# A change to a kernel

A Trainium2 kernel in raw Bass. Each change is traced through the code before it is run; then its result is given, and at the end why.

## The inputs

From the reference program:

~~~python
D_MODEL = 1024
BATCH = 1
SEQ = 512
DEPTH = 1
GRID_W = 64
PLE_DIM = 256
ATT_HEADS = 8
ATT_KV_HEADS = 2
HEAD_DIM = 128
Q_BLOCK = 128
ROPE_THETA = 10000.0
DN_HEADS = 8
DN_DK = 128
DN_DV = 128
CONV_K = 5
CHUNK = 64
EPS = 1e-6
ATT_W = ATT_HEADS * HEAD_DIM
KV_W = ATT_KV_HEADS * HEAD_DIM
DN_KW = DN_HEADS * DN_DK
DN_VW = DN_HEADS * DN_DV
IN_SIZES = (ATT_W, KV_W, KV_W, ATT_W,
            DN_KW, DN_KW, DN_VW, 2 * DN_HEADS, 2 * DN_HEADS, DN_VW,
            D_MODEL, D_MODEL)
IN_W = ATT_W + 2 * KV_W + ATT_W + 2 * DN_KW + DN_VW + 4 * DN_HEADS + DN_VW + 2 * D_MODEL
CTX_LEN = 256
GLA_HEADS = 4
GLA_DK = 64
GLA_DV = 128
GLA_WIDTH = GLA_HEADS * GLA_DV
GATE_RANK = 16
GATE_NORMALIZER = 16.0
POOL_WINDOWS = (2, 4, 8, 16)
POOL_GROUP = 128
POOL_WIDTH = POOL_GROUP * len(POOL_WINDOWS)
MIX_WIDTH = GLA_WIDTH + POOL_WIDTH
Q_COLS = GLA_HEADS * GLA_DK
K_COLS = GLA_HEADS * GLA_DK
V_COLS = GLA_WIDTH
G_COLS = GLA_WIDTH
A_COLS = 2 * GATE_RANK
OFF_K = Q_COLS
def setup_inputs(seed=0):
    out = dict(first_inputs(seed))
    for name, value in second_inputs(seed + 1).items():
        if name != "x":
            out[name + "_2"] = value
    return out
def setup_inputs(seed=0):
    import zlib
    import numpy as np
    out = dict(_drawn_inputs(seed))
    spreads = {}
    factors = {'q_norm': 7.639,
     'k_norm': 8.0,
     'ple_norm': 3.0,
     'norm1_g_2': 3.633,
     'b_decay_2': 3.991,
     'gla_norm_g_2': 23.201,
     'pool_scale_2': 15.747,
     'dn_norm': 5.037,
     'norm_post': 3.817,
     'norm2_g_2': 8.0}
    for name, (base, spread) in spreads.items():
        noise = np.random.default_rng([zlib.crc32(name.encode()), seed]).standard_normal(out[name].shape)
        drawn = base * np.exp(spread * noise) if base else spread * noise
        out[name] = __import__('jax').numpy.asarray(drawn.astype(out[name].dtype))
    for name, factor in factors.items():
        out[name] = (out[name] * factor).astype(out[name].dtype)
    return out
~~~

## The kernel

This version passes the check below. Parts that the changes do not touch are left out, as marked.

~~~python
from contextlib import ExitStack
import numpy as np
import concourse.bass as bass
from concourse import mybir
F32 = mybir.dt.float32
U32 = mybir.dt.uint32
ALU = mybir.AluOpType
ACT = mybir.ActivationFunctionType
AXX = mybir.AxisListType.X
P = 128
SEQ, DM = 512, 1024
NT = SEQ // P
KC = DM // P
EPS = 1e-6
HD = 128
NH, NKV = 8, 2
# ... lines 17 to 21 left out
NTC = CTX // P
CH2 = 64
H2, DK2, DV2 = 4, 64, 128
# ... lines 25 to 30 stand in the diff
WC = 256
NW = 2
LEVELS = 7
C_ID, C_ONE, C_LE, C_GE = 0, 128, 256, 384
C_LV = 512
C_BLE = C_LV + 2 * LEVELS * P
# ... lines 37 to 43 stand in the diff
    i = np.arange(P)
    p, f = i[:, None], i[None, :]
    c = np.zeros((P, C_N), np.float32)
# ... lines 47 to 58 left out
    c[:, C_BGT:C_BGT + P] = same & (p > f)
    c[:, C_BLT:C_BLT + P] = same & (p < f)
    c[:, C_EPS] = EPS
# ... lines 62 to 67 stand in the diff
    ang = np.concatenate([(t // GRID_W).astype(np.float32)[:, None] * inv,
                          (t % GRID_W).astype(np.float32)[:, None] * inv], axis=1)
    rope = np.stack([np.cos(ang), np.sin(ang)], axis=1).astype(np.float32)
# ... lines 71 to 84 left out
class Lane:
    def __init__(self, eng, chain):
        self.eng, self.chain = eng, chain
        self.raised, self.followed = {}, {}
        self.i, self.per, self.at = None, {}, None
    def value(self, table, sem):
        n = table[sem]
        if self.i is None or not self.per.get((id(table), sem), 0):
            return n
        return self.i * self.per[(id(table), sem)] + n
    def did(self, ins, sem=None, also=()):
        sem = self.chain if sem is None else sem
        ins.then_inc(sem, 1)
        self.raised[sem] = self.raised.get(sem, 0) + 1
        self.eng.wait_ge(sem, self.value(self.raised, sem))
        for s in also:
            self.raise_(s)
    def raise_(self, sem, n=1):
        self.raised[sem] = self.raised.get(sem, 0) + n
        self.eng.sem_inc(sem, n)
    def need(self, sem, n=1):
        self.followed[sem] = self.followed.get(sem, 0) + n
        self.eng.wait_ge(sem, self.value(self.followed, sem))
    def enter(self, i, raised, followed):
        self.i = i
        self.per = {}
        for s, n in raised.items():
            self.raised.setdefault(s, 0)
            self.per[(id(self.raised), s)] = n
        for s, n in followed.items():
            self.followed.setdefault(s, 0)
            self.per[(id(self.followed), s)] = n
        self.at = (dict(self.raised), dict(self.followed))
    def leave(self, turns):
        for table, before in ((self.raised, self.at[0]), (self.followed, self.at[1])):
            for s in table:
                per = self.per.get((id(table), s), 0)
                assert table[s] - before.get(s, 0) == per, (s, table[s] - before.get(s, 0), per)
                table[s] = before.get(s, 0) + turns * per
        self.i, self.per = None, {}
def build(nc, a, out, dumps):
    ctx = ExitStack()
    with ctx:
# ... lines 128 to 131 left out
        const = sb("const", C_N)
        ident = const[:, C_ID:C_ID + P]
        ones = const[:, C_ONE:C_ONE + P]
# ... lines 135 to 144 left out
        mod = sb("mod", 48, 2)
# ... lines 146 to 148 left out
        gain = sb("gain", 3 * KC)
        gpar = sb("gpar", 3, 16)
        kcol = sb("kcol", 2, 4)
        ARENA = 44100
        arena = sb("arena", ARENA)
        top = [0]
        def at(off, *shape):
            n = int(np.prod(shape))
            assert off + n <= ARENA, (off, n)
            top[0] = off + n
            v = arena[:, off:off + n]
            if len(shape) == 1:
                return v
            names = "abcde"[:len(shape)]
            return v.rearrange(f"p ({' '.join(names)}) -> p {' '.join(names)}",
                               **{k: s for k, s in zip(names[1:], shape[1:])})
        K = 256
        hT = at(0, KC, SEQ)
        mixT = at(16 * K, KC, SEQ)
        B = 32 * K
# ... lines 169 to 185 left out
        vtok = at(B + 48 * K, NT, NH, HD)
        oacc = at(B + 64 * K, NT, NH, HD)
        state = at(B + 80 * K, 2, NH, HD)
        gbuf = at(top[0], 8, NT, 16)
# ... lines 190 to 207 left out
        xn = at(B + 16 * K, NT, DM)
# ... lines 209 to 236 left out
        kb = at(8 * K, 2, 2, SEQ)
        sprev = at(16 * K, 2, 2, 8, P)
        scm = at(G, 4, SEQ)
# ... lines 240 to 272 stand in the diff
        for k in range(NW):
            s["ld_w", k] = sem(f"ld_w{k}")
        for k in range(2):
            s["ld_win", k] = sem(f"ld_win{k}")
            s["ld_wout", k] = sem(f"ld_wout{k}")
# ... lines 278 to 309 left out
            stream(("wo2", b), a["w_out_2"][0], b * WC, WC)
        def slot_view(n):
            _, _, kc, m = weights[n]
# ... lines 313 to 318 stand in the diff
        def tile_of(d, st):
            return st if d == 0 else NT - 1 - st
        def hcols(d, hg):
            return slice(d * 8 + hg * 4, d * 8 + hg * 4 + 4)
        def spread(v, n=P):
            return v.unsqueeze(2).broadcast_to([P, v.shape[1], n])
        def over(v, m):
            return v.unsqueeze(1).broadcast_to([P, m, v.shape[1]])
        def by4(v):
            return v.rearrange("p (h n) -> p h n", h=4)
# ... lines 329 to 345 left out
        def _(sp):
            issued = [0]
            def load(dst, src, name):
                sp.dma_start(dst, src).then_inc(s[name], 16)
            def stream_to(key):
                while True:
                    n = issued[0]
                    k, src, _, _ = weights[n]
                    if n >= NW:
                        sp.wait_ge(s["w_used"], n - NW + 1)
                    sp.dma_start(slot_view(n), src).then_inc(s["ld_w", n % NW], 16)
# ... lines 357 to 359 left out
            def rows(dst, row, src, n):
                sp.dma_start(dst[row:row + n, :], src.rearrange("(r n) -> r n", n=P)).then_inc(s["ld_vecs"], 16)
# ... lines 362 to 381 left out
            sp.wait_ge(s["phase"], 4 * 3)
# ... lines 383 to 388 left out
            sp.wait_ge(s["phase"], 4 * 4)
# ... lines 390 to 394 left out
            for g in range(2):
                sp.dma_start(pm[:, g, :, :], a["c_pool"][:, g, :, :]).then_inc(s["ld_pm", g], 16)
            stream_to(("p2", 1))
            for g in range(2, 4):
                sp.wait_ge(s["pool_used"], g - 1)
                sp.dma_start(pm[:, g % 2, :, :], a["c_pool"][:, g, :, :]).then_inc(s["ld_pm", g % 2], 16)
            stream_to(("wo2", 3))
            sp.wait_ge(s["phase"], 4 * 6)
# ... lines 403 to 418 stand in the diff
            for name, ap in dumps:
                sp.dma_start(name, ap).then_inc(s["ld_out"], 16)
            sp.wait_ge(s["ld_out"], 16 * (NT + len(dumps)))
        @block.tensor
        def _(pe):
# ... lines 424 to 427 left out
            mm, tr = nc.tensor.matmul, nc.tensor.transpose
            def bank(r):
                n = jobs[r]
                if n >= 4:
                    pe.wait_ge(s["free_" + r], n - 3)
                jobs[r] += 1
                return banks[r][:, n % 4, :]
# ... lines 435 to 440 left out
            def used(n=1):
                for _ in range(n):
                    pe.drain().then_inc(s["w_used"], 1)
# ... lines 444 to 446 left out
            def product(o, pairs):
                for n, (l, r) in enumerate(pairs):
                    m = mm(o, l, r, start=(n == 0), stop=(n == len(pairs) - 1))
                return m
# ... lines 451 to 463 left out
            pe.wait_ge(s["ld_const"], 16)
            pe.wait_ge(s["ld_vecs"], 160)
# ... lines 466 to 488 left out
            for i in range(NH * NT + 1):
                h, t = divmod(i, NT)
                if i < NH * NT:
                    o = bank("s")
                    mm(o, qkT[:, h, t * P:(t + 1) * P], qkT[:, NH + h // (NH // NKV), :], start=True,
                       stop=True).then_inc(s["full_s"], 1)
                if i >= 1:
# ... lines 496 to 499 left out
                    if t == NT - 1:
# ... lines 501 to 503 left out
                        product(o, [(atok[:, k, kv:kv + HD], pT[:, h % 2, k, :]) for k in range(NT)])\
                            .then_inc(s["full_v"], 1)
# ... lines 506 to 524 left out
            m.then_inc(s["full_v"], 1)
            for j in range(24 + 1):
# ... lines 527 to 532 left out
                if j > 16:
                    pe.wait_ge(s["silu_ready"], j)
                    turn("s", [cst[:, (j - 1) % 2, t * P:(t + 1) * P] for t in range(NT)])
            for j in range(16 + 2):
                if j < 16:
                    L.need(s["sq_ready"])
                    o = bank("s")
                    mm(o, ones, cst[:, j % 2, :], start=True, stop=True).then_inc(s["full_s"], 1)
                if j >= 2 + 8:
                    pe.wait_ge(s["norm_ready"], j - 1)
# ... lines 543 to 545 left out
            def ada_slot():
# ... lines 547 to 553 left out
                m.then_inc(s["full_s"], 1)
                used()
                ada[0] += 1
            for n, (st, hg) in enumerate(PAIRS):
# ... lines 558 to 589 left out
                for d in range(2):
                    L.need(s["kbe_ready", d])
                    L.need(s["tt_ready", d])
# ... lines 593 to 599 stand in the diff
                    four("v", lambda h: [(g[C_TT][:, h, :], g[C_VB][:, h, :])] +
                         ([(g[C_Z][:, h, :], state[:, d, hg * 4 + h, :])] if st else []))
                for d in range(2):
# ... lines 603 to 635 left out
            pe.wait_ge(s["ld_p"], 16)
# ... lines 637 to 703 left out
            for g in range(4 + 1):
                if g < 4:
                    pe.wait_ge(s["ld_pm", g % 2], 16 * (g // 2 + 1))
                    o = bank("v")
                    product(o, [(p2[:, k, g * P:(g + 1) * P], pm[:, g % 2, k, :]) for k in range(NT)])\
                        .then_inc(s["full_v"], 1)
                    pe.drain().then_inc(s["pool_used"], 1)
                if g >= 1:
                    L.need(s["mT_ready"])
                    o = bank("s")
                    mm(o, wpool[:, g - 1, :], pmT[:, (g - 1) % 2, :], start=True, stop=True)\
                        .then_inc(s["full_s"], 1)
            phase(5)
            L.need(s["a2_ready"], 4)
            for t in range(NT + NTC):
# ... lines 719 to 724 left out
                m.then_inc(s["full_s"], 1)
            L.need(s["la_ready"], NT + NTC)
            for d in range(2):
                for m2 in range(2):
# ... lines 729 to 732 left out
                    m.then_inc(s["full_s"], 1)
# ... lines 734 to 736 left out
                    m.then_inc(s["full_s"], 1)
            for t in range(NT + NTC):
# ... lines 739 to 742 left out
                m.then_inc(s["full_s"], 1)
            L.need(s["kst_ready"], NT + NTC)
            L.need(s["k2_ready"])
            for n in range(12):
                for d in range(2):
# ... lines 748 to 753 left out
                    m.then_inc(s["full_v"], 1)
            L.need(s["qb_ready"], 4)
            L.need(s["sprev_ready"])
            for h in range(H2):
                m2, hp = h // 2, slice((h % 2) * 64, (h % 2) * 64 + 64)
                for d in range(2):
# ... lines 760 to 763 left out
                    m.then_inc(s["full_v"], 1)
# ... lines 765 to 775 left out
                m.then_inc(s["full_s"], 1)
                L.need(s["sq2_ready"])
                o = bank("s")
                mm(o, ones, eb[:, h % 2, :], start=True, stop=True).then_inc(s["full_s"], 1)
            L.need(s["cat_ready"], 8)
            for c0 in (0, 4):
# ... lines 782 to 785 left out
                m.then_inc(s["full_v"], 1)
# ... lines 787 to 797 left out
            pe.wait_ge(s["ld_wrt"], 32)
            for t in range(NT):
                token_tile("v", wrt, t, h3T, 0, 36)
            for c0 in (0, 4):
                o = bank("v")
                for c in range(4):
# ... lines 804 to 812 stand in the diff
                    nv[0] += 1
                    pe.wait_ge(s["free_v"], i * VJ + (v0 + k - 3))
                    return psv[:, (v0 + k) % 4, :]
                def sbank():
                    k = ns[0]
# ... lines 818 to 837 stand in the diff
            L = Lane(act, s["chain_s"])
            seen = [0]
            A = nc.scalar.activation
            def full():
                L.need(s["full_s"])
                seen[0] += 1
                return pss[:, (seen[0] - 1) % 4, :]
# ... lines 845 to 853 left out
            def phase(n):
                act.sem_inc(s["phase"])
# ... lines 856 to 871 left out
            for i in range(NH * NT):
                L.need(s["negmax_ready"])
                b = full()
                if i >= 2:
                    act.wait_ge(s["pT_ready"], i - 1)
# ... lines 877 to 879 left out
            def gate(tmp, func):
                n = ntmp[0]
                ntmp[0] += 1
                if n >= 2:
                    act.wait_ge(s["tmp_used"], n - 1)
# ... lines 885 to 890 left out
            act.wait_ge(s["ld_gpar"], 32)
# ... lines 892 to 905 left out
            for j in range(16 + 3):
# ... lines 907 to 909 left out
                if 1 <= j <= 16:
                    n = j - 1
                    if n >= 2:
                        act.wait_ge(s["norm_ready"], n - 1)
# ... lines 914 to 925 left out
            for n, (st, hg) in enumerate(PAIRS):
                for d in range(2):
                    g = grp[d]
# ... lines 929 to 935 stand in the diff
                for d in range(2):
                    g = grp[d]
                    L.need(s["x_ready", d])
# ... lines 939 to 980 left out
            for t in range(NT + NTC):
                b = full()
                if t >= 2:
                    act.wait_ge(s["la_ready"], t - 1)
# ... lines 985 to 988 left out
            for n in range(4):
                d, m2 = divmod(n, 2)
                b = full()
                if n >= 2:
                    act.wait_ge(s["qb_ready"], n - 1)
# ... lines 994 to 1003 left out
            for h in range(H2):
                b = full()
                if h >= 2:
                    act.wait_ge(s["o2_ready"], h - 1)
# ... lines 1008 to 1013 left out
            for t in range(NT):
                L.need(s["lg_ready"])
                L.did(A(rtr[:, 7, 0:4], lg[:, 0:4], ACT.Exp, bias=rtr[:, 8, 0:1], accum_out=rtr[:, 8, 1:2]),
                      s["lexp_ready"])
# ... lines 1018 to 1030 stand in the diff
            L = Lane(pool, s["chain_p"])
            TT = nc.gpsimd.tensor_tensor
            def phase(n):
                pool.sem_inc(s["phase"])
# ... lines 1035 to 1038 left out
            for n, (st, hg) in enumerate(PAIRS):
                H4 = slice(hg * 4, hg * 4 + 4)
                for d in range(2):
# ... lines 1042 to 1049 stand in the diff
                    g = grp[d]
                    L.need(s["l_ready", d])
                    for k in range(2):
                        lv = const[:, C_LV + (d * LEVELS + k) * P:C_LV + (d * LEVELS + k + 1) * P]
                        L.did(TT(g[C_C0 + k], g[C_D1], over(lv, 4), ALU.mult), s["c_ready", d])
                for k in range(2, LEVELS):
                    for d in range(2):
# ... lines 1057 to 1061 left out
                        lv = const[:, C_LV + (d * LEVELS + k) * P:C_LV + (d * LEVELS + k + 1) * P]
                        L.did(TT(g[C_C0 + k % 2], g[C_D1], over(lv, 4), ALU.mult), s["c_ready", d])
                        if k == 2:
# ... lines 1065 to 1071 stand in the diff
                            L.need(s["e_ready", d])
                            L.need(s["glast_ready", d])
                            L.did(TT(g[C_E], g[C_E], qT[:, H4, t * P:(t + 1) * P], ALU.mult), s["qg_ready", d])
                for d in range(2):
                    L.need(s["zz_ready", d], 2)
            phase(3)
# ... lines 1078 to 1083 stand in the diff
            seen = [0]
            V = nc.vector
            def full():
                L.need(s["full_v"])
                seen[0] += 1
                return psv[:, (seen[0] - 1) % 4, :]
            def phase(n):
                dve.sem_inc(s["phase"])
# ... lines 1092 to 1095 left out
                L.did(V.tensor_scalar(v, v, 1.0 / n, EPS, ALU.mult, ALU.add), s["rs_in"])
                L.need(s["rs_out"])
                L.did(V.reciprocal(v, v))
            def mul(o, x, y, *sig):
                L.did(V.tensor_tensor(o, x, y, ALU.mult), *sig)
            def add(o, x, y, *sig):
                L.did(V.tensor_tensor(o, x, y, ALU.add), *sig)
# ... lines 1103 to 1113 left out
            for t in range(NT):
                if t == 0:
                    dve.wait_ge(s["ld_x"], 64)
# ... lines 1117 to 1125 left out
                L.did(V.tensor_copy(gb[:, t, :], b[:, 0:32]), s["free_v"])
            dve.wait_ge(s["ld_rope"], 16)
            dve.wait_ge(s["ld_qkn"], 32)
            for t in range(NT):
                dve.wait_ge(s["atok_ready"], 17 + t)
# ... lines 1131 to 1147 left out
            for i in range(NH * NT + 1):
                if i < NH * NT:
                    dve.wait_ge(s["full_s"], S_ATT + i + 1)
# ... lines 1151 to 1153 left out
                if i >= 1:
# ... lines 1155 to 1161 left out
                    if h >= 2 and t == 0:
                        dve.wait_ge(s["oT_ready"], h - 1)
                    L.did(V.tensor_copy(pT[:, h % 2, :, t * P:(t + 1) * P], by4(b)), s["pT_ready"], [s["free_v"]])
                    if t == NT - 1:
                        b = full()
                        L.did(V.tensor_copy(oT[:, h, :], b), s["oT_ready"], [s["free_v"]])
# ... lines 1168 to 1179 left out
            dve.wait_ge(s["ld_gpar"], 32)
# ... lines 1181 to 1188 left out
            L.did(V.tensor_copy(gz[1], b[:, 0:64].rearrange("p (t n) -> p t n", t=NT)), s["gG_ready"],
                  [s["free_v"]])
            L.need(s["ga_ready"])
            mul(gz[4], gz[3], gz[2])
            for j in range(24):
                b = full()
                if j >= 2:
                    dve.wait_ge(s["silu_ready"], j - 1)
# ... lines 1197 to 1205 left out
            for j in range(16):
# ... lines 1207 to 1209 left out
                v = qT[:, j, :] if j < 8 else kT[:, j - 8, :]
                mul(v, v, r, s["norm_ready"])
            phase(2)
# ... lines 1213 to 1219 stand in the diff
                    L.did(V.tensor_scalar(g[C_D1], x, 0.0, None, ALU.max))
                    L.did(V.tensor_scalar(x, x, 0.0, None, ALU.min), s["x_ready", d])
                for d in range(2):
                    g, t = grp[d], tile_of(d, st)
                    L.need(s["d1_ready", d])
                    b = full()
                    mul(g[C_D1], by4(b), g[C_D1], s["free_v"])
# ... lines 1227 to 1233 stand in the diff
                    g = grp[d]
                    L.need(s["c_ready", d])
                    b = full()
                    L.did(V.tensor_tensor(g[C_T], over(ident, 4), g[C_C0], ALU.subtract))
                    L.did(V.tensor_tensor(g[C_TT], over(ident, 4), by4(b), ALU.subtract), s["tt_ready", d],
                          [s["free_v"], s["t_ready", d]])
# ... lines 1240 to 1246 left out
                        L.did(V.tensor_tensor(g[C_TT], g[C_TT], by4(b), ALU.subtract), s["tt_ready", d],
                              [s["free_v"]] * (2 if k < LEVELS - 1 else 1))
                for d in range(2):
                    b = full()
                    L.did(V.tensor_copy(grp[d][C_VN], by4(b)), s["vn_ready", d], [s["free_v"]])
# ... lines 1252 to 1256 left out
                        L.did(V.tensor_copy(o, by4(b)), s["free_v"])
# ... lines 1258 to 1302 left out
            dve.wait_ge(s["ld_rows"], 32)
            dve.wait_ge(s["ld_res"], 64)
# ... lines 1305 to 1308 left out
                    L.did(V.tensor_copy(x1T[:, c0:c0 + 4, t * P:(t + 1) * P], by4(b)), s["x1T_ready"],
                          [s["free_v"]])
# ... lines 1311 to 1340 left out
                    L.did(V.tensor_copy(v2[:, t, b2 * 256:(b2 + 1) * 256], b[:, 0:256]), s["free_v"])
# ... lines 1342 to 1344 left out
                    L.did(V.tensor_copy(a2T[0:RANK, d, c0:c0 + n], b[0:RANK, 0:n]), s["a2_ready"], [s["free_v"]])
# ... lines 1346 to 1348 left out
                    L.did(V.tensor_copy(p2[:, t, b2 * 256:(b2 + 1) * 256], b[:, 0:256]), s["p2_ready"],
                          [s["free_v"]])
            for g in range(4):
                b = full()
                if g >= 2:
                    dve.wait_ge(s["cat_ready"], g - 1)
                L.did(V.tensor_copy(pmT[:, g % 2, :], b), s["mT_ready"], [s["free_v"]])
# ... lines 1356 to 1359 left out
                L.did(V.scalar_tensor_tensor(y, z, -1.0, z, ALU.mult, ALU.max), s["absz_ready"])
# ... lines 1361 to 1401 left out
                L.did(V.tensor_copy(gtrow[:, c0:c0 + 512], b), s["free_v"])
# ... lines 1403 to 1417 left out
            iota = const[:, C_IOTA:C_IOTA + NE]
            R = [rtr[:, k, :] for k in range(10)]
            L.did(V.memset(R[0][:, 0:8], -1e30))
            for t in range(NT):
                b = full()
                L.did(V.tensor_copy(lg, b[:, 0:36]), s["free_v"])
# ... lines 1424 to 1438 left out
                L.did(V.tensor_tensor(R[8][:, 2:3], R[1][:, 9:10], R[1][:, 8:9], ALU.subtract), s["lg_ready"])
                L.need(s["lexp_ready"])
                L.did(V.tensor_scalar(R[8][:, 3:4], R[8][:, 2:3], 1.0, None, ALU.add))
# ... lines 1442 to 1476 stand in the diff
                squares(x3[:, t, :], ss[:, t:t + 1], jr)
            inv_root(ss[:, 0:NT], DM)
            dve.wait_ge(s["ld_rowf"], 16)
# ... lines 1480 to 1496 left out
~~~

## The check

Each version is built for the chip and then run in the instruction-level simulator with its race detector on. The run must end, and the outputs must be finite and agree with the reference within bounds. A version can fail by a data race, a semaphore race, a deadlock, NaN or inf, wrong values, a read of memory that it has not written, or a refusal by the build. The simulator fills memory that was never written with NaN and refuses most reads of bytes that still belong to an earlier tile.

## Change 1, to the kernel above

~~~diff
--- before.py
+++ after.py
@@ -25,6 +25,10 @@
 RANK = 16
 WINDOWS = (2, 4, 8, 16)
 NE, NG, EPG, DE = 32, 4, 8, 256
+CAP = 64
+ROUNDS = SEQ // CAP
+SLOTS = ROUNDS * NE * CAP
+XPT = 4
 O_AQ, O_AK, O_AV, O_AZ = 0, 1024, 1280, 1536
 O_DQ, O_DB, O_DZ, O_GA, O_GD = 2560, 5632, 5664, 6688, 7712
 O2_Q, O2_K, O2_V, O2_G, O2_A, O2_P = 0, 256, 512, 1024, 1536, 1568
@@ -37,7 +41,9 @@
 C_BGE, C_BGT, C_BLT = C_BLE + P, C_BLE + 2 * P, C_BLE + 3 * P
 C_EPS = C_BLE + 4 * P
 C_IOTA = C_EPS + 4
-C_N = C_IOTA + 32
+C_TOK = C_IOTA + 32
+C_LT = C_TOK + NT
+C_N = C_LT + P
 V_PRE, V_DN, V_N1, V_N2, V_GLA, V_PS, V_BADA, V_C, V_CC = 0, 8, 9, 17, 25, 26, 30, 78, 86
 V_N = 94
 def shape_constants():
@@ -62,6 +68,8 @@
     c[:, C_EPS + 1] = HD * EPS
     c[:, C_EPS + 2] = 1.0
     c[:, C_IOTA:C_IOTA + 32] = np.arange(32)
+    c[:, C_TOK:C_TOK + NT] = p + P * np.arange(NT)
+    c[:, C_LT:C_LT + P] = p < f
     nf = HD // 4
     inv = (np.float32(ROPE_THETA) ** (-np.arange(nf, dtype=np.float32) / np.float32(nf))).astype(np.float32)
     t = np.arange(SEQ)
@@ -240,33 +248,59 @@
         x3 = x1
         yacc = xn
         h3T = h2T
-        hid = at(16 * K, 2, 2, SEQ)
-        sil = at(24 * K, 4, SEQ)
         rowf = at(B, DM)
         rowg = at(B + 4 * K, DM)
         wrt = at(B + 8 * K, KC, 36)
-        gcol = at(B + 12 * K, 2, NT)
+        xg = at(16 * K, 2, DM)
+        xe = at(24 * K, 2, KC, CAP)
+        sil = at(28 * K, 2, 2 * CAP)
+        hid = at(29 * K, 2, 2 * CAP)
+        yb = at(0, 2, DM)
         win = at(B + 48 * K, 2, KC, 2 * DE)
         wout = at(top[0], 2, 2, DM)
-        gates = at(top[0], NT, NE)
         rtr = at(top[0], 10, NE)
         lg = at(top[0], 36)
         jr = at(top[0], DM)
+        pick = at(top[0], NT, 2, NE)
+        picked = at(top[0], NT, NE)
+        place = at(top[0], NT, NE)
+        ewt = at(top[0], NT, 2)
+        eid = at(top[0], NT, 2)
+        slot_f = at(top[0], NT, 2)
+        slot_u = at(top[0], 2 * NT).bitcast(U32)
+        tmax = at(top[0], 16)
+        turns_u = at(top[0], 2).bitcast(U32)
+        table = at(top[0], 2, CAP)
+        index = at(top[0], ROUNDS * NE + 4).bitcast(U32)
+        icol = at(top[0], 2).bitcast(U32)
+        zero = at(top[0], P)
+        ygat = at(top[0], 2, NT, DM)
+        back_f = at(top[0], ROUNDS, 2 * NT)
+        back_u = at(top[0], ROUNDS, 2 * NT).bitcast(U32)
+        bcol = at(top[0], 2 * NT).bitcast(U32)
+        tround = at(top[0], NT, 2)
+        def scratch(name, *shape):
+            return nc.dram_tensor(name, list(shape), F32, kind="Internal").ap()
+        xn_dram = scratch("xn_dram", SEQ, DM)
+        table_dram = scratch("table_dram", SLOTS, 1)
+        y_dram = scratch("y_dram", NE * CAP + 1, DM)
+        y_store = y_dram[0:NE * CAP, :].rearrange("(i q c) n -> i q c n", q=XPT, c=CAP)
         psv = ctx.enter_context(nc.psum_tensor("psv", [P, 4, 512], F32))
         pss = ctx.enter_context(nc.psum_tensor("pss", [P, 4, 512], F32))
-        names = """chain_v chain_s chain_p phase full_v free_v full_s free_s w_used
-            ld_const ld_vecs ld_x ld_rope ld_qkn ld_gpar ld_res ld_p ld_rows ld_ctx ld_small ld_rowf ld_wrt
-            cols_ready xn_ready hT_ready rs_in rs_out atok_ready rope_ready qkT_ready negmax_ready
-            probs_ready probsn_ready pT_ready oT_ready tmp_ready tmp_used oz_ready
-            ga_ready ga_step gg_ready gG_ready conv_ready silu_ready vtok_ready sq_ready rt_ready norm_ready ktok_ready
-            on_ready onT_ready dz_ready mixT_ready mo_ready x1_ready x1T_ready pinT_ready sg_ready x2_ready
-            mod_ready h2_ready hc_ready p2_ready mT_ready k2_ready a2_ready z_ready absz_ready lz_ready la_ready
-            bexp_ready qb_ready kexp_ready kst_ready sprev_ready sc_ready o2_ready sq2_ready rt2_ready cat_ready
-            x3_ready h3_ready lg_ready lexp_ready ld_out moe_used sil_ready sil_free hid_ready y_ready out_ready
-            pool_used""".split()
+        names = """chain_v chain_s chain_p phase full_v free_v full_s free_s w_used ld_const ld_vecs ld_x ld_rope
+            ld_qkn ld_gpar ld_res ld_p ld_rows ld_ctx ld_small ld_rowf ld_wrt cols_ready xn_ready hT_ready
+            rs_in rs_out atok_ready rope_ready qkT_ready negmax_ready probs_ready probsn_ready pT_ready
+            oT_ready tmp_ready tmp_used oz_ready ga_ready ga_step gg_ready gG_ready conv_ready silu_ready
+            vtok_ready sq_ready rt_ready norm_ready ktok_ready on_ready dz_ready mixT_ready mo_ready
+            x1_ready x1T_ready pinT_ready sg_ready x2_ready mod_ready h2_ready hc_ready p2_ready mT_ready
+            k2_ready a2_ready z_ready absz_ready lz_ready la_ready bexp_ready qb_ready kexp_ready kst_ready
+            sprev_ready sc_ready o2_ready sq2_ready rt2_ready cat_ready x3_ready h3_ready lg_ready
+            lexp_ready ld_out moe_used sil_ready hid_ready out_ready picked_ready icol_ready bcol_ready combined yacc_ready xn_saved table_zeroed
+            slots_ready scattered table_loaded index_ready xg_k0 xg_k1 xe_ready y1_ready st_y0 st_y1
+            ygat_ready turns_ready sil_used pool_used""".split()
         s = {n: sem(n) for n in names}
-        for n in ("r_copied e_ready glast_ready x_ready d1_ready d2_ready l_ready kcol_ready at_pre at_ready "
-                  "c_ready t_ready tt_ready zz_ready vb_ready kbe_ready kdec_ready qg_ready nwt_ready vn_ready "
+        for n in ("e_ready glast_ready x_ready d1_ready d2_ready l_ready at_pre at_ready "
+                  "c_ready t_ready tt_ready zz_ready kbe_ready kdec_ready qg_ready nwt_ready vn_ready "
                   "group_done").split():
             for d in range(2):
                 s[n, d] = sem(f"{n}{d}")
@@ -313,6 +347,10 @@
             return wslot[:, n % NW, 0:kc * m].rearrange("p (c n) -> p c n", c=kc)
         win_src = a["w_expert_in_2"][0].rearrange("(i k) (c p) n -> i k p c n", k=2, p=P)
         wout_src = a["w_expert_out_2"][0].rearrange("(i k) (c p) n -> i k p c n", k=2, p=P)
+        win_next, wout_next = win_src[1:NE // 2], wout_src[1:NE // 2]
+        def rounds_of(eng):
+            eng.wait_ge(s["turns_ready"], 1)
+            return eng.value_load(turns_u[0:1, 0:1], min_val=1, max_val=ROUNDS)
         S_ATT = 2 + 24 + 12
         PAIRS = [(st, hg) for st in range(NT) for hg in range(2)]
         C_X, C_D1, C_E, C_C0, C_C1, C_T, C_TT, C_Z, C_VB, C_KBE, C_KDEC, C_VN = range(12)
@@ -403,16 +441,29 @@
             load(wrt[:, :, 0:4], a["w_router_group_2"][0].rearrange("(c p) n -> p c n", p=P), "ld_wrt")
             load(wrt[:, :, 4:36], a["w_router_expert_2"][0].rearrange("(c p) n -> p c n", p=P), "ld_wrt")
             load(rowf, a["final_norm_g_2"].rearrange("(a n) -> a n", a=1).partition_broadcast(P), "ld_rowf")
+            for t in range(NT):
+                sp.wait_ge(s["x3_ready"], t + 1)
+                load(xn_dram[t * P:(t + 1) * P, :], xn[:, t, :], "xn_saved")
+            sp.wait_ge(s["slots_ready"], 1)
+            load(table_dram.rearrange("(p n) o -> p (n o)", p=P), zero, "table_zeroed")
+            load(y_dram[NE * CAP:, :].rearrange("o (p n) -> (o p) n", p=KC), zero[0:KC, :], "table_zeroed")
             for k in range(2):
                 sp.dma_start(win[:, k, :, :], win_src[0, k]).then_inc(s["ld_win", k], 16)
                 sp.dma_start(wout[:, k, :, :], wout_src[0, k]).then_inc(s["ld_wout", k], 16)
-            win_next = win_src[1:NE // 2]
-            wout_next = wout_src[1:NE // 2]
-            with sp.Fori(0, NE // 2 - 1) as i:
-                for k in range(2):
-                    sp.wait_ge(s["moe_used"], i * 2 + (k + 1))
-                    sp.dma_start(win[:, k, :, :], win_next[i, k]).then_inc(s["ld_win", k], 16)
-                    sp.dma_start(wout[:, k, :, :], wout_next[i, k]).then_inc(s["ld_wout", k], 16)
+            sp.wait_ge(s["scattered"], 16 * 2 * NT)
+            load(table, table_dram.rearrange("(b p n) o -> p b (n o)", b=2, p=P), "table_loaded")
+            rounds = rounds_of(sp)
+            with sp.Fori(0, rounds) as r:
+                with sp.Fori(0, NE // 2 - 1) as i:
+                    for k in range(2):
+                        sp.wait_ge(s["moe_used"], r * NE + i * 2 + (k + 1))
+                        sp.dma_start(win[:, k, :, :], win_next[i, k]).then_inc(s["ld_win", k], 16)
+                        sp.dma_start(wout[:, k, :, :], wout_next[i, k]).then_inc(s["ld_wout", k], 16)
+                with sp.If(r + 1 < rounds):
+                    for k in range(2):
+                        sp.wait_ge(s["moe_used"], r * NE + (NE - 1 + k))
+                        sp.dma_start(win[:, k, :, :], win_src[0, k]).then_inc(s["ld_win", k], 16)
+                        sp.dma_start(wout[:, k, :, :], wout_src[0, k]).then_inc(s["ld_wout", k], 16)
             for t in range(NT):
                 sp.wait_ge(s["out_ready"], t + 1)
                 sp.dma_start(out[0, t * P:(t + 1) * P, :], x3[:, t, :]).then_inc(s["ld_out"], 16)
@@ -593,7 +644,6 @@
                     four("s", lambda h: [(grp[d][C_KBE][:, h, :], grp[d][C_TT][:, h, :])])
                 for d in range(2):
                     g = grp[d]
-                    L.need(s["vb_ready", d])
                     L.need(s["nwt_ready", d])
                     if st:
                         pe.wait_ge(s["group_done", d], n - 1)
@@ -804,9 +854,27 @@
                     m = mm(o[:, c * P:(c + 1) * P], mod[:, 40 + c0 + c, 0:1].broadcast_to([P, P]), ident,
                            start=True, stop=True)
                 m.then_inc(s["full_v"], 1)
+            L.need(s["picked_ready"], NT)
+            for t in range(NT):
+                o = bank("v")
+                product(o[:, 0:NE], [(ones, picked[:, q, :]) for q in range(t)] +
+                        [(const[:, C_LT:C_LT + P], picked[:, t, :])]).then_inc(s["full_v"], 1)
+            o = bank("v")
+            product(o[:, 0:NE], [(ones, picked[:, q, :]) for q in range(NT)]).then_inc(s["full_v"], 1)
+            pe.wait_ge(s["table_loaded"], 16)
+            turn_slots = bank("v")
+            for k in range(2):
+                m = tr(turn_slots[0:CAP, k * P:(k + 1) * P], table[:, k, :], ident)
+            m.then_inc(s["full_v"], 1)
+            pe.wait_ge(s["xg_k0"], 16)
+            o = bank("v")
+            for c in range(KC):
+                m = tr(o[:, c * CAP:(c + 1) * CAP], xg[0:CAP, 0, c * P:(c + 1) * P], ident[0:CAP, 0:CAP])
+            m.then_inc(s["full_v"], 1)
             v0, s0 = jobs["v"], jobs["s"]
-            VJ, SJ = 20, 4
-            with pe.Fori(0, NE // 2) as i:
+            VJ, SJ = 3 * XPT, 2 * XPT
+            rounds = rounds_of(pe)
+            with pe.Fori(0, rounds * (NE // XPT)) as i:
                 nv, ns = [0], [0]
                 def vbank():
                     k = nv[0]
@@ -818,20 +886,28 @@
                     ns[0] += 1
                     pe.wait_ge(s["free_s"], i * SJ + (s0 + k - 3))
                     return pss[:, (s0 + k) % 4, :]
-                for k in range(2):
-                    pe.wait_ge(s["ld_win", k], i * 16 + 16)
-                    for j in range(2):
-                        for get, full, c0 in ((sbank, "full_s", 0), (vbank, "full_v", DE)):
-                            o = get()
-                            product(o, [(win[:, k, c, c0 + j * P:c0 + (j + 1) * P], h3T[:, c, :])
-                                        for c in range(KC)]).then_inc(s[full], 1)
-                    pe.wait_ge(s["hid_ready"], i * 4 + (2 * k + 2))
-                    pe.wait_ge(s["ld_wout", k], i * 16 + 16)
-                    for t in range(NT):
-                        for c0 in (0, 512):
-                            o = vbank()
-                            product(o, [(hid[:, k, c, t * P:(t + 1) * P], wout[:, k, c, c0:c0 + 512])
-                                        for c in range(2)]).then_inc(s["full_v"], 1)
+                for q in range(XPT):
+                    k = q % 2
+                    nth = i * (XPT // 2) + (q // 2 + 1)
+                    pe.wait_ge(s["ld_win", k], nth * 16)
+                    pe.wait_ge(s["xe_ready"], i * XPT + (q + 1))
+                    pe.wait_ge(s[f"xg_k{1 - k}"], nth * 16 if k == 0 else nth * 16 + 16)
+                    a_bank, u_bank, turn_bank = sbank(), vbank(), vbank()
+                    for o, full, c0 in ((a_bank, "full_s", 0), (u_bank, "full_v", DE)):
+                        for j in range(2):
+                            m = product(o[:, j * CAP:(j + 1) * CAP],
+                                        [(win[:, k, c, c0 + j * P:c0 + (j + 1) * P], xe[:, k, c, :])
+                                         for c in range(KC)])
+                        m.then_inc(s[full], 1)
+                    for c in range(KC):
+                        m = tr(turn_bank[:, c * CAP:(c + 1) * CAP], xg[0:CAP, 1 - k, c * P:(c + 1) * P],
+                               ident[0:CAP, 0:CAP])
+                    m.then_inc(s["full_v"], 1)
+                    pe.wait_ge(s["hid_ready"], i * XPT + (q + 1))
+                    pe.wait_ge(s["ld_wout", k], nth * 16)
+                    for get, full, c0 in ((sbank, "full_s", 0), (vbank, "full_v", 512)):
+                        product(get()[0:CAP, :], [(hid[:, k, c * CAP:(c + 1) * CAP], wout[:, k, c, c0:c0 + 512])
+                                                  for c in range(2)]).then_inc(s[full], 1)
                     pe.drain().then_inc(s["moe_used"], 1)
         @block.scalar
         def _(act):
@@ -929,7 +1005,7 @@
                     if n:
                         L.need(s["group_done", d])
                     b = full()
-                    L.did(A(g[C_X], by4(b), ACT.Copy), s["r_copied", d])
+                    L.did(A(g[C_X], by4(b), ACT.Copy))
                     L.did(A(g[C_E], by4(b), ACT.Exp), s["e_ready", d], [s["free_s"]])
                     last = P - 1 if d == 0 else 0
                     L.did(A(glast[:, d, :], g[C_E][:, :, last], ACT.Copy), s["glast_ready", d])
@@ -1018,13 +1094,28 @@
                 L.need(s["lg_ready"])
                 L.did(A(rtr[:, 8, 2:3], rtr[:, 8, 2:3], ACT.Exp), s["lexp_ready"])
             q0 = seen[0]
-            with act.Fori(0, NE // 2) as i:
-                L.enter(i, {s["sil_ready"]: 4, s["free_s"]: 4}, {s["full_s"]: 4, s["sil_free"]: 4})
-                for n in range(4):
-                    L.need(s["full_s"])
-                    L.need(s["sil_free"])
-                    L.did(A(sil[:, n, :], pss[:, (q0 + n) % 4, :], ACT.Silu), s["sil_ready"], [s["free_s"]])
-                L.leave(NE // 2)
+            act.sem_inc(s["st_y0"], 16)
+            act.sem_inc(s["st_y1"], 16)
+            rounds = rounds_of(act)
+            with act.Fori(0, rounds) as r:
+                act.wait_ge(s["combined"], r + 1)
+                with act.Fori(0, NE // XPT) as ir:
+                    i = r * (NE // XPT) + ir
+                    L.enter(i, {s["sil_ready"]: XPT, s["free_s"]: 2 * XPT, s["chain_s"]: XPT},
+                            {s["full_s"]: 2 * XPT, s["sil_used"]: XPT, s["y1_ready"]: XPT})
+                    for q in range(XPT):
+                        k = q % 2
+                        L.need(s["full_s"])
+                        L.need(s["sil_used"])
+                        L.did(A(sil[:, k, :], pss[:, (q0 + 2 * q) % 4, 0:2 * CAP], ACT.Silu), s["sil_ready"],
+                              [s["free_s"]])
+                        L.need(s["full_s"])
+                        act.wait_ge(s[f"st_y{k}"], (i * (XPT // 2) + (q // 2 + 1)) * 16)
+                        L.did(A(yb[0:CAP, k, 0:512], pss[0:CAP, (q0 + 2 * q + 1) % 4, :], ACT.Copy), None,
+                              [s["free_s"]])
+                        L.need(s["y1_ready"])
+                        act.dma_start(y_store[ir, q], yb[0:CAP, k, :]).then_inc(s[f"st_y{k}"], 16)
+                    L.leave(0)
             root(ss[:, 0:NT])
         @block.gpsimd
         def _(pool):
@@ -1042,8 +1133,7 @@
                     g, t = grp[d], tile_of(d, st)
                     if n:
                         L.need(s["group_done", d])
-                    L.did(TT(g[C_VB], vtok[:, t, H4, :], spread(gbuf[:, 3, t, hcols(d, hg)]), ALU.mult),
-                          s["vb_ready", d])
+                    L.did(TT(g[C_VB], vtok[:, t, H4, :], spread(gbuf[:, 3, t, hcols(d, hg)]), ALU.mult))
                     L.did(TT(g[C_KBE], ktok[:, t, H4, :], spread(gbuf[:, 4, t, hcols(d, hg)]), ALU.mult),
                           s["kbe_ready", d])
                 for d in range(2):
@@ -1065,7 +1155,6 @@
                             L.need(s["at_pre", d])
                             L.did(TT(g[C_X], g[C_X], over(tri[d], 4), ALU.mult), s["at_ready", d])
                         if k == 3:
-                            L.need(s["kcol_ready", d])
                             L.did(TT(g[C_KDEC], ktok[:, t, H4, :], spread(kcol[:, d, :]), ALU.mult),
                                   s["kdec_ready", d])
                         if k == 4:
@@ -1078,6 +1167,48 @@
             phase(4)
             phase(5)
             phase(6)
+            pool.wait_ge(s["xn_saved"], 16 * NT)
+            pool.wait_ge(s["table_zeroed"], 32)
+            for t in range(NT):
+                for k in range(2):
+                    nc.gpsimd.indirect_dma_start(
+                        table_dram, bass.IndirectOffsetOnAxis(slot_u[:, 2 * t + k:2 * t + k + 1], 0),
+                        const[:, C_TOK + t:C_TOK + t + 1], None).then_inc(s["scattered"], 16)
+            def gather(k):
+                nc.gpsimd.indirect_dma_start(
+                    xg[0:CAP, k, :], None, xn_dram, bass.IndirectOffsetOnAxis(icol[0:CAP, k:k + 1], 0))\
+                    .then_inc(s[f"xg_k{k}"], 16)
+            L.need(s["index_ready"])
+            for k in range(2):
+                L.did(nc.gpsimd.tensor_copy(icol[0:CAP, k:k + 1], index[0:CAP, k:k + 1]))
+                gather(k)
+            rounds = rounds_of(pool)
+            with pool.Fori(0, rounds) as r:
+                with pool.Fori(0, NE // XPT) as ir:
+                    i = r * (NE // XPT) + ir
+                    for q in range(XPT):
+                        k = q % 2
+                        pool.wait_ge(s["xe_ready"], i * XPT + (q + 1))
+                        nc.gpsimd.tensor_copy(icol[0:CAP, k:k + 1], index[0:CAP, bass.ds(i * XPT + (q + 2), 1)])\
+                            .then_inc(s["icol_ready"], 1)
+                        pool.wait_ge(s["icol_ready"], 1)
+                        gather(k)
+                        pool.sem_inc(s["icol_ready"], -1)
+                for k in range(2):
+                    pool.wait_ge(s[f"st_y{k}"], r * (NE // 2 * 16) + (NE // 2 * 16 + 16))
+                pool.wait_ge(s["combined"], r + 1)
+                nc.gpsimd.tensor_copy(bcol, back_u[:, bass.ds(r, 1), :].rearrange("p o n -> p (o n)"))\
+                    .then_inc(s["bcol_ready"], 1)
+                pool.wait_ge(s["bcol_ready"], 1)
+                for t in range(NT):
+                    for k in range(2):
+                        nc.gpsimd.indirect_dma_start(
+                            ygat[:, k, t, :], None, y_dram,
+                            bass.IndirectOffsetOnAxis(bcol[:, 2 * t + k:2 * t + k + 1], 0))\
+                            .then_inc(s["ygat_ready"], 16)
+                pool.sem_inc(s["bcol_ready"], -1)
+            for k in range(2):
+                pool.wait_ge(s[f"xg_k{k}"], rounds * (NE // 2 * 16) + 16)
         @block.vector
         def _(dve):
             L = Lane(dve, s["chain_v"])
@@ -1213,7 +1344,6 @@
             for n, (st, hg) in enumerate(PAIRS):
                 for d in range(2):
                     g, t = grp[d], tile_of(d, st)
-                    L.need(s["r_copied", d])
                     L.need(s["e_ready", d])
                     x = g[C_X]
                     L.did(V.tensor_tensor(x, x, spread(gbuf[:, 1, t, hcols(d, hg)]), ALU.subtract))
@@ -1227,7 +1357,7 @@
                     mul(g[C_D1], g[C_D1], spread(gbuf[:, 3, t, hcols(d, hg)]), s["l_ready", d])
                     L.need(s["d2_ready", d])
                     last = P - 1 if d == 0 else 0
-                    L.did(V.tensor_copy(kcol[:, d, :], g[C_X][:, :, last]), s["kcol_ready", d])
+                    L.did(V.tensor_copy(kcol[:, d, :], g[C_X][:, :, last]))
                     b = full()
                     mul(g[C_X], by4(b), g[C_X], s["at_pre", d], [s["free_v"]])
                 for d in range(2):
@@ -1442,35 +1572,85 @@
                 mul(R[8][:, 3:4], R[8][:, 3:4], R[8][:, 1:2])
                 L.did(V.reciprocal(R[8][:, 4:5], R[8][:, 3:4]))
                 mul(R[8][:, 5:6], R[8][:, 4:5], R[8][:, 2:3])
-                L.did(V.tensor_scalar(R[6], iota, R[3][:, 8:9], R[8][:, 4:5], ALU.is_equal, ALU.mult))
-                L.did(V.tensor_scalar(R[5], iota, R[3][:, 9:10], R[8][:, 5:6], ALU.is_equal, ALU.mult))
-                add(gates[:, t, :], R[5], R[6])
+                for k in range(2):
+                    L.did(V.tensor_copy(ewt[:, t, k:k + 1], R[8][:, 4 + k:5 + k]))
+                    L.did(V.tensor_copy(eid[:, t, k:k + 1], R[3][:, 8 + k:9 + k]))
+                    L.did(V.tensor_scalar(pick[:, t, k, :], iota, R[3][:, 8 + k:9 + k], None, ALU.is_equal))
+                add(picked[:, t, :], pick[:, t, 0, :], pick[:, t, 1, :])
+                L.raise_(s["picked_ready"])
             for c0 in (0, 512):
                 b = full()
                 L.did(V.tensor_copy(rowg[:, c0:c0 + 512], b), s["free_v"])
-            L.did(V.memset(yacc[:, :, :], 0.0))
-            L.raise_(s["sil_free"], 4)
+            for t in range(NT):
+                b = full()
+                L.did(V.tensor_copy(place[:, t, :], b[:, 0:NE]), s["free_v"])
+                for k in range(2):
+                    u = tmax[:, 0:1]
+                    mul(R[5], pick[:, t, k, :], place[:, t, :])
+                    L.did(V.tensor_reduce(u, R[5], AXX, ALU.add))
+                    L.did(V.tensor_scalar(R[6][:, 0:ROUNDS - 1], iota[:, 1:ROUNDS], float(CAP), u, ALU.mult, ALU.is_le))
+                    L.did(V.tensor_reduce(tmax[:, 1:2], R[6][:, 0:ROUNDS - 1], AXX, ALU.add))
+                    L.did(V.tensor_copy(tround[:, t, k:k + 1], tmax[:, 1:2]))
+                    L.did(V.scalar_tensor_tensor(u, tmax[:, 1:2], float((NE - 1) * CAP), u, ALU.mult, ALU.add))
+                    L.did(V.scalar_tensor_tensor(slot_f[:, t, k:k + 1], eid[:, t, k:k + 1], float(CAP), u,
+                                                 ALU.mult, ALU.add))
+            b = full()
+            L.did(V.tensor_reduce(tmax[:, 2:3], b[:, 0:NE], AXX, ALU.max), s["free_v"])
+            L.did(V.tensor_scalar(tmax[:, 8:8 + ROUNDS], iota[:, 0:ROUNDS], float(CAP), tmax[:, 2:3], ALU.mult, ALU.is_lt))
+            L.did(V.tensor_reduce(tmax[:, 3:4], tmax[:, 8:8 + ROUNDS], AXX, ALU.add))
+            L.did(V.tensor_copy(turns_u[:, 0:1], tmax[:, 3:4]), s["turns_ready"])
+            L.did(V.memset(zero, 0.0))
+            rnd, slf = tround.rearrange("p t k -> p (t k)"), slot_f.rearrange("p t k -> p (t k)")
+            for r in range(ROUNDS):
+                o = back_f[:, r, :]
+                L.did(V.tensor_scalar(o, slf, float(-NE * CAP * (r + 1)), None, ALU.add))
+                L.did(V.scalar_tensor_tensor(o, rnd, float(r), o, ALU.is_equal, ALU.mult))
+                L.did(V.tensor_scalar(o, o, float(NE * CAP), None, ALU.add))
+            L.did(V.tensor_copy(back_u, back_f))
+            dve.wait_ge(s["xn_saved"], 16 * NT)
+            L.did(V.memset(yacc, 0.0))
+            L.did(V.memset(index[:, ROUNDS * NE:], 0))
+            L.did(V.tensor_copy(slot_u, slot_f.rearrange("p t k -> p (t k)")), s["slots_ready"])
+            b = full()
+            L.did(V.tensor_copy(index[0:CAP, 0:ROUNDS * NE], b[0:CAP, 0:ROUNDS * NE]), s["index_ready"],
+                  [s["free_v"]])
+            def to_xe(b, k):
+                o = xe[:, k, :, :]
+                L.did(V.tensor_tensor(o, b.rearrange("p (c n) -> p c n", c=KC), spread(gain[:, 16:24], CAP),
+                                      ALU.mult), s["free_v"])
+                add(o, o, spread(mod[:, 24:32, 0], CAP), s["xe_ready"])
+            to_xe(full(), 0)
+            L.raise_(s["sil_used"], 2)
             q0 = seen[0]
-            with dve.Fori(0, NE // 2) as i:
-                L.enter(i, {s["chain_v"]: 2, s["hid_ready"]: 4, s["y_ready"]: 16, s["free_v"]: 20, s["sil_free"]: 4},
-                        {s["full_v"]: 20, s["sil_ready"]: 4})
-                nv = 0
-                for k in range(2):
-                    L.did(V.tensor_copy(gcol[:, k, :], gates[:, :, bass.ds(i * 2 + k, 1)].rearrange("p t o -> p (t o)")))
-                    for j in range(2):
+            rounds = rounds_of(dve)
+            dve.sem_inc(s["combined"])
+            with dve.Fori(0, rounds) as r:
+                with dve.Fori(0, NE // XPT) as ir:
+                    i = r * (NE // XPT) + ir
+                    L.enter(i, {s["hid_ready"]: XPT, s["free_v"]: 3 * XPT, s["sil_used"]: XPT, s["xe_ready"]: XPT,
+                                s["y1_ready"]: XPT},
+                            {s["full_v"]: 3 * XPT, s["sil_ready"]: XPT})
+                    for q in range(XPT):
+                        k = q % 2
                         L.need(s["sil_ready"])
                         L.need(s["full_v"])
-                        L.did(V.tensor_tensor(hid[:, k, j, :], psv[:, (q0 + nv) % 4, :], sil[:, 2 * k + j, :],
-                                              ALU.mult), s["hid_ready"], [s["free_v"], s["sil_free"]])
-                        nv += 1
-                    for t in range(NT):
-                        for c0 in (0, 512):
-                            L.need(s["full_v"])
-                            v = yacc[:, t, c0:c0 + 512]
-                            L.did(V.scalar_tensor_tensor(v, psv[:, (q0 + nv) % 4, :], gcol[:, k, t:t + 1], v,
-                                                         ALU.mult, ALU.add), s["y_ready"], [s["free_v"]])
-                            nv += 1
-                L.leave(NE // 2)
+                        L.did(V.tensor_tensor(hid[:, k, :], psv[:, (q0 + 3 * q) % 4, 0:2 * CAP], sil[:, k, :], ALU.mult),
+                              s["hid_ready"], [s["free_v"], s["sil_used"]])
+                        L.need(s["full_v"])
+                        to_xe(psv[:, (q0 + 3 * q + 1) % 4, :], 1 - k)
+                        L.need(s["full_v"])
+                        dve.wait_ge(s[f"st_y{k}"], (i * (XPT // 2) + (q // 2 + 1)) * 16)
+                        L.did(V.tensor_copy(yb[0:CAP, k, 512:DM], psv[0:CAP, (q0 + 3 * q + 2) % 4, :]), s["y1_ready"],
+                              [s["free_v"]])
+                    L.leave(0)
+                dve.wait_ge(s["ygat_ready"], r * (32 * NT) + 32 * NT)
+                for t in range(NT):
+                    for k in range(2):
+                        ins = V.scalar_tensor_tensor(yacc[:, t, :], ygat[:, k, t, :], ewt[:, t, k:k + 1],
+                                                     yacc[:, t, :], ALU.mult, ALU.add)
+                        ins.then_inc(s["yacc_ready"], 1)
+                        dve.wait_ge(s["yacc_ready"], r * (2 * NT) + (2 * t + k + 1))
+                dve.sem_inc(s["combined"])
             for t in range(NT):
                 mul(yacc[:, t, :], yacc[:, t, :], rowg)
                 add(x3[:, t, :], x3[:, t, :], yacc[:, t, :])
~~~

### Trace

1. The diff, in order.
- Constants: CAP=64, ROUNDS=8, SLOTS=16384, XPT=4; `C_TOK`, `C_LT` add 132 columns to `const`.
- Arena: `xg`, `xe`, `sil`, `hid`, `yb` replace the dense MoE tiles; routing tiles and `ygat` go on top; DRAM scratch `xn_dram`, `table_dram`, `y_dram`.
- Semaphores: `r_copied`, `vb_ready`, `kcol_ready`, `onT_ready`, `sil_free`, `y_ready` go; about twenty come.
- SP: saves xn, zeroes scratch, loads the table, streams weights per round.
- PE: prefix counts, table turn, a flat loop over rounds*8 trips of four experts.
- ACT: silu, first half of yb, store. Pool: scatters, gathers. DVE: slots, rounds, `to_xe`, hid, combine.

2. Space. wout ends at 128*256=32768. Adding rtr 320, lg 36, jr 1024 gives 34148; pick/picked/place 512 gives 34660; four 8-wide tiles 34692; tmax and turns 34710; table 34838; index 260 gives 35098; icol, zero 35228; ygat 8192 gives 43420; back_f, back_u 43548; bcol, tround 43564. ARENA is 44100. Below B: xg 16K–24K, xe 24K–28K, sil to 29K, hid to 30K, B=32K. `const` grows 528 bytes; the total of the other tiles is left out.

3. Removed waits. Does DVE still see C_X before subtracting? ACT's Copy goes through `L.did`, which waits on chain_s before the Exp that raises `e_ready`. Pool completes C_VB through chain_p before raising `kbe_ready`, which PE needs before its C_VB product. DVE completes kcol before the multiply raising `at_pre`; Pool needs `at_pre` at k==2 and reads kcol at k==3. All three orders survive transitively. No printed line uses `onT_ready`.

4. Slot arithmetic. `C_LT` as lhsT is p<f, so place is the exclusive count in a tile, with ones adding earlier tiles. For place 130: iota*64<=130 holds for 1 and 2, round 2; u=130+2*31*64=4098; plus 64e gives 2*2048+64e+2. Correct. Place at most 511 gives round 7. Turns counts 64r<max; max 130 gives 3. For back: matching round gives slf-2048r, otherwise 2048, the zero row of `y_dram`. All values are below 2^24. ewt pairs R[8] columns 4,5 with R[3] columns 8,9, matching the removed gate lines.

5. Table path. SP zeroes after `slots_ready`, which follows `memset(zero)`; Pool scatters after `table_zeroed` 32; SP reads after scattered 128, the full sum of eight. Row b*128+p is round*32+e, so the transpose puts it at index column round*32+e, 64 rows. Columns 256–259 are memset; the last prefetch reads 255+2=257. Empty slots point at token 0, a valid row. `xn_dram` is covered by Pool's wait on `xn_saved` 64; yacc, aliased on xn, is zeroed only after the same count. The meaning of `x3_ready` rests on a left-out line.

6. Could the prologue deadlock? PE jobs on v: two rowg, four place, one total, the table turn, the first xg turn. DVE's `full()` calls come in that order, each raising `free_v`. DVE reaches `slots_ready` before its table `full()`; SP then zeroes, Pool scatters, SP loads, PE turns, DVE raises `index_ready`, Pool gathers, PE turns xg 0. It closes.

7. PE loop banks. Each expert uses three v banks (u, turn, y high) and two s banks (a, y low). DVE reads q0+3q, +1, +2; ACT reads q0+2q, +1. VJ=12 and SJ=8 divide by 4, so the bank number is trip-independent. The wait i*VJ+v0+k-3 demands release of the job four earlier. M=64 products fit one bank, and the second j group in the bank starts only after the first has finished.

8. xg. At q=0 PE wants expert 1: `xg_k1` at 16. At q=1, expert 2: `xg_k0` nth*16+16=32. Trip 1, q=3: nth=4, expert 8 is the fifth on k0, 80. Pool regathers xg[k] only after `xe_ready` i*4+q+1, which DVE raises after the turn, so one gather per semaphore is in flight and icol[k]'s former reader is done. At the end each k has 1+16*rounds gathers, matching Pool's last wait rounds*256+16.

9. icol_ready falls by `sem_inc(...,-1)`. Can another wait meet it wrongly? Only Pool waits on it and the wait precedes both the gather and the decrement; the next increment is a later Pool copy. bcol_ready follows the same sequence. The Trainium skill does not say anything against a negative step.

10. xe, hid, sil, yb. DVE writes xe[1-k] after the turn's `full_v`; PE matmuls complete in program order, so expert q-1's reads are finished. hid[k] likewise follows u of q. sil[k] waits `sil_used` seeded 2, so use q-2 is over. yb: `act.sem_inc(s["st_y0"],16)` lets the first trip through at 16; q=2 wants 32, first store landed; both writers check, and the store follows ACT's chain wait and `y1_ready`.

11. The DMA engines page of the Trainium skill asks that a DMA semaphore be 0 at first use, yet st_y starts at 16. Does a count become ambiguous? The seed precedes the store on ACT, every threshold is 16 plus complete stores, and a k has one store in flight. The order therefore holds; whether the check objects to the seed itself remains a small uncertainty.

12. Lane counts. ACT raises sil 4, free_s 8, chain_s 4; follows full_s 8, sil_used 4, y1 4. DVE raises hid 4, free_v 12, sil_used 4, xe 4, y1 4; follows full_v 12, sil 4. The assertions hold. `leave(0)` leaves tables at the pre-loop value; would later waits pass early? DVE's chain_v is untouched in the loop, yacc using its own semaphore. ACT's chain_s does grow, but only `root` follows; its body is left out, and `rs_in`/`rs_out` do not move in the loop.

13. Round edges. ACT's round r waits combined r+1: 1 at entry, 2 after round 0. Pool waits st_y 272 at r=0 (seed plus 16 stores), gathers eight tiles, DVE waits 128, then raises combined. So y_dram, ygat and bcol are rewritten only after use. PE may run ahead into round 1 and stalls on hid_ready, holding nothing DVE needs for combine. SP: moe_used r*32+2i+k+1 frees win[k]; the If reloads experts 0,1 after 31+k. With rounds 1 no reload is expected.

14. yb at 0 may lie on h3T; ACT writes it after `turns_ready`, which follows all router products. Each engine's `value_load` waits `turns_ready`, and the word is never rewritten.

15. Forecast: no certain fault. The riskiest new access is the icol/xg refill while PE still turns xg, closed by `pool.wait_ge(s["xe_ready"], i * XPT + (q + 1))`. Residual doubts are the seeded DMA semaphore, chain_s after the loop, and left-out lines. A pass is expected.

Verdict before the run: it passes the check (chance of passing: 77 in 100).

### Result

The version passed the check.

## Why change 1 passed

A near version failed with a data race:

~~~text
RaceCondition: Single-core race (core 0)
WRITE(arena) without proper synchronization with prior op READ(arena) that updates xn_saved to 16, but this WRITE only waited on xn_saved >= 0. The prior op is SDMA packets on HWDGE queue of SP (qSPDynamicHW) engines 0,1,2,3,4,5,6,7,8,9,10,11,12,13,14,15 (#128 on engine 0).
Prior Instruction I-273 :  SP DMACopy wait:S[x3_ready]>=1 out=[dt.float32@xn_dram_set:[[1024, 128], [1, 1024]]] in=[dt.float32@arena_set+12288:[[44100, 128], [1, 1024]]] queue=qSPDynamicHW mode=Copy oob_is_err=True cce_op=AluOpType.bypass single_packet=False ant_dge_precooked=True  update:S[xn_saved]+=16
[cut]
~~~

From that version to this one (the hunks that bear on the fault; 8 others are left out):

~~~diff
--- before.py
+++ after.py
@@ -1608,4 +1608,5 @@
                 L.did(V.tensor_scalar(o, o, float(NE * CAP), None, ALU.add))
             L.did(V.tensor_copy(back_u, back_f))
+            dve.wait_ge(s["xn_saved"], 16 * NT)
             L.did(V.memset(yacc, 0.0))
             L.did(V.memset(index[:, ROUNDS * NE:], 0))
~~~

The near version broke at the reuse of `xn`. Under `yacc = xn`, SP's saves to `xn_dram` read the arena that DVE clears with `V.memset(yacc, 0.0)`. Issuing a save proves nothing about its read being over; the DMA engines page makes the full completion count of the semaphore the proof that the data has landed.

This version has `dve.wait_ge(s["xn_saved"], 16 * NT)` directly before the memset: 16 × 4 = 64, the total of all four saves, so no partial count can meet it.

The near version lacked that line. Its message names I-273, the SP copy reading `arena_set+12288`, which is `xn` at B + 16K = 48 × 256, and a write that `only waited on xn_saved >= 0`. The writer is cut off; it is likely the yacc memset, the printed write to those columns next in line. Pool's own wait on 64, as printed for this version, would not cover it: DVE's memset comes before `slots_ready` and so before anything Pool could pass on to it.

The rule is in the message, a write over a pending DMA read must be synchronized with that read, here through that DMA's semaphore, and the page agrees. The other differing lines are not shown at fault by this run.

On a chip. No chip run of this version is shown, and a pass in the simulator leaves that open.

The trace in hindsight. The forecast was right. Step 5 decided it: it names yacc "aliased on xn" and "zeroed only after the same count", which is the very line the near version lacks. Step 15 ranked the `xg` refill as riskiest instead; that order also holds. The arena sum 43564, `index` column 257, the `xg` count 80 and the store count 272 recount correctly. The pass settles, for the check only, the seed on `st_y0` and `st_y1`, the negative steps of step 9 and `chain_s` after the loop. Steps 5 and 12 rested on left-out lines for `x3_ready` and `root`.

To carry over. When a change saves a tile to DRAM by DMA and then clears the same bytes under another name, check that the clearing engine itself waits for the full count of all those saves, or is ordered after an engine that did.
